# A change to a kernel

A Trainium2 kernel in raw Bass. Each change is traced through the code before it is run; then its result is given, and at the end why.

## The inputs

From the reference program:

~~~python
D_MODEL = 1024
BATCH = 1
SEQ = 512
DEPTH = 2
CHUNK = 64
N_META = 16
Q_BLOCK = 128
HEAD_DIM = 64
DIFF_WIDTH = D_MODEL // 2
FOX_WIDTH = D_MODEL - DIFF_WIDTH
DIFF_HEADS = DIFF_WIDTH // (2 * HEAD_DIM)
FOX_HEADS = FOX_WIDTH // HEAD_DIM
ROT_DIM = HEAD_DIM // 4
ROPE_THETA = 500000.0
RMS_EPS = 1e-6
SUBLN_EPS = 1e-5
COL_SIZES = (DIFF_WIDTH, DIFF_WIDTH, DIFF_WIDTH, DIFF_WIDTH,
             FOX_WIDTH, FOX_WIDTH, FOX_WIDTH, FOX_HEADS, FOX_WIDTH)
D_IN = 4 * DIFF_WIDTH + 4 * FOX_WIDTH + FOX_HEADS
DEPTH_2 = 1
MEM_LEN = 256
NSA_HEADS = 8
NSA_KV_HEADS = 2
NSA_GROUP = NSA_HEADS // NSA_KV_HEADS
SB_HEADS = 8
MIX_WIDTH = (NSA_HEADS + SB_HEADS) * HEAD_DIM
CMP_LEN = 32
CMP_STRIDE = 16
CMP_HIDDEN = 256
SEL_BLOCK = 64
SEL_TOPK = 16
WINDOW = 512
ROT_DIM_2 = HEAD_DIM // 4
MEM_HEADS = 4
D_FF = 2816
NORM_EPS = 1e-6
NEG = -1e30
FORCE_SCORE = 1e4
KV_W = NSA_KV_HEADS * HEAD_DIM
IN_COLS = sum(IN_SPLITS)
_drawn_inputs = setup_inputs
def setup_inputs(seed=0):
    out = dict(first_inputs(seed))
    for name, value in second_inputs(seed + 1).items():
        if name != "x":
            out[name + "_2"] = value
    return out
def setup_inputs(seed=0):
    import zlib
    import numpy as np
    out = dict(_drawn_inputs(seed))
    spreads = {}
    factors = {'forget_bias': 3.593,
     'subln_gain': 5.716,
     'nsa_q_norm_2': 8.0,
     'nsa_kc_norm_2': 8.0,
     'nsa_ks_norm_2': 8.0,
     'nsa_kw_norm_2': 8.0,
     'cmp_pos_k_2': 8.0,
     'cmp_pos_v_2': 3.254,
     'mem_x_norm_2': 8.0,
     'mem_kv_norm_2': 8.0,
     'mem_q_norm_2': 8.0,
     'mem_k_norm_2': 8.0,
     'ffn2_norm_2': 3.24}
    for name, (base, spread) in spreads.items():
        noise = np.random.default_rng([zlib.crc32(name.encode()), seed]).standard_normal(out[name].shape)
        drawn = base * np.exp(spread * noise) if base else spread * noise
        out[name] = __import__('jax').numpy.asarray(drawn.astype(out[name].dtype))
    for name, factor in factors.items():
        out[name] = (out[name] * factor).astype(out[name].dtype)
    return out
~~~

## The kernel

This version passes the check below. Parts that the changes do not touch are left out, as marked.

~~~python
import math
from contextlib import ExitStack
import numpy as np
import concourse.bass as bass
from concourse import mybir
F32 = mybir.dt.float32
F32R = mybir.dt.float32r
I32 = mybir.dt.int32
ALU = mybir.AluOpType
ACT = mybir.ActivationFunctionType
AX = mybir.AxisListType
D = 1024
T = 512
M = 16
L = M + T
# ... lines 16 to 18 left out
CW = 1056
# ... lines 20 to 59 left out
PART = {key: i for i, key in enumerate(k for k, _, s in CHUNKS if s)}
# ... lines 61 to 90 left out
        self.sem, self.n, self.at = sem, 0, Values()
# ... lines 92 to 111 left out
    def wait_ge(self, sem, value):
        if value > self.seen.get(sem, 0):
            self.e.wait_ge(sem, value)
            self.seen[sem] = value
def program(nc, wstream, wpairs, xT, memT, pos, const, param, out):
# ... lines 117 to 120 left out
    with ctx:
# ... lines 122 to 125 left out
        def sb(name, shape, dt=F32, at=None):
            return (at or ctx).enter_context(nc.sbuf_tensor(name, shape, dt))
        tile, rows, sums, rot = signal("tile"), signal("rows"), signal("sums"), signal("rot")
        score, flip, pv, turn, one_mm = signal("score"), signal("flip"), signal("pv"), signal("turn"), signal("one_mm")
        w_hi, x_hi, sq, a_out = signal("w_hi"), signal("x_hi"), signal("sq"), signal("a_out")
        prob, a_flip, a_end, a_one = signal("prob"), signal("a_flip"), signal("a_end"), signal("a_one")
        acc, x_norm, v_lo, v_out, roped = signal("acc"), signal("x_norm"), signal("v_lo"), signal("v_out"), signal("roped")
        peak, v_flip, mixed, v_end, v_one = signal("peak"), signal("v_flip"), signal("mixed"), signal("v_end"), signal("v_one")
        w_lo, x_lo, p_meta, p_one = signal("w_lo"), signal("x_lo"), signal("p_meta"), signal("p_one")
        s_hi, s_lo, w_sum = signal("s_hi"), signal("s_lo"), signal("w_sum")
        every = [s_hi, s_lo, w_sum, tile, rows, sums, rot, score, flip, pv, turn, one_mm, w_hi, x_hi, sq, a_out, prob, a_flip, a_end,
                 a_one, acc, x_norm, v_lo, v_out, roped, peak, v_flip, mixed, v_end, v_one, w_lo, x_lo, p_meta, p_one]
# ... lines 138 to 155 left out
        wh = [sb(f"wh{i}", [128, CW], F32R) for i in range(2)]
        wl = [sb(f"wl{i}", [128, CW], F32R) for i in range(2)]
# ... lines 158 to 168 left out
        rst = sb("rst", [128, L])
        tmpn = sb("tmpn", [128, 2, L])
# ... lines 171 to 173 left out
        osb, fin = tmpn, xb
        PS = ctx.enter_context(nc.psum_tensor("ps", [128, 8 * 512], F32))
# ... lines 176 to 197 left out
        LF = sb("LF", [128, 3, 40], at=one)
        one.close()
        mid = ExitStack()
        cs = sb("cs", [128, 2, T], at=mid)
        cos2, sin2 = cs[:, 0, :], cs[:, 1, :]
# ... lines 203 to 210 stand in the diff
        KSW = sb("KSW", [128, 2, 2, 2, T], F32R, at=nsa)
        VSW = sb("VSW", [128, 4, 256], at=nsa)
        Gt = sb("Gt", [128, 4, 24], at=nsa)
        KC = sb("KC", [128, 2, 32], at=nsa)
        VC = sb("VC", [128, 8, 64], at=nsa)
# ... lines 216 to 225 left out
        SPb = sb("SPb", [128, 2, 4, T], at=two)
        Ab = sb("Ab", [128, 2, 4, T], at=two)
        RT = sb("RT", [128, 2, T], at=two)
        two.close()
# ... lines 230 to 270 left out
        for i, (key, _, whole) in enumerate(CHUNKS):
            slot_user[i] = (whole, key)
        pair_raw = raw + rawx + [HF[:, 4 * T:6 * T], HF[:, 6 * T:8 * T], xs[:, :, :].rearrange("p a b -> p (a b)")]
        pair_wh, pair_wl = wh + whx, wl + wlx
# ... lines 275 to 299 left out
        def early_room(st):
            return [tile["wout", 1, 7]] if st == "ffn1" else [v_out["mo", 7], v_lo["ffn1", "act", 21],
# ... lines 302 to 348 left out
        def split_hi(e, on, p):
            if p >= len(PARTS):
                return
            c = CHUNK[PARTS[p]]
            n = CHUNKS[c][1]
            on.wait_ge(d_raw[c % 2], 16 * (c // 2 + 1))
            if p >= 2:
                on.wait_ge(*tile[PARTS[p - 2]])
            for s in half_handed(p):
                on.wait_ge(*s)
            e.activation(wh[p % 2][:, 0:n], raw[c % 2][:, 0:n], ACT.Copy).then_inc(*w_hi(p))
        def split_lo(e, on, p):
            if p >= len(PARTS):
                return
            c = CHUNK[PARTS[p]]
            n = CHUNKS[c][1]
            on.wait_ge(*w_hi[p])
            e.tensor_tensor(wl[p % 2][:, 0:n], raw[c % 2][:, 0:n], wh[p % 2][:, 0:n].bitcast(F32),
                            ALU.subtract).then_inc(*w_lo(p))
# ... lines 368 to 371 left out
        def split_lo_dve(e, on, p):
            c = CHUNK[PARTS[p]]
            on.wait_ge(*w_hi[p])
            e.tensor_tensor(wl[p % 2][:, 0:1024], raw[c % 2][:, 0:1024], wh[p % 2][:, 0:1024].bitcast(F32),
                            ALU.subtract).then_inc(*s_lo(*PARTS[p]))
# ... lines 377 to 380 left out
        def early_tile(e, on, key, o, n, x_hi_of, x_lo_of, src, between=None):
# ... lines 382 to 397 left out
        def feature_tile(e, on, key, o, n, c0, x, src=None, nk=KT, col=None, last=True):
# ... lines 399 to 431 left out
        def norm_pe(e, on, st, n, halves, k0, a0, extra=None):
# ... lines 433 to 441 left out
        def norm_act_scale(e, on, st, n, halves, k0, last, r):
            o = split_cols(PS[:, 512 * k0:512 * (k0 + halves)], halves, n // halves)
            on.wait_ge(*sums[st, last, halves - 1])
            e.activation(three(r, halves), o, ACT.Ln, bias=1e-6).then_inc(*a_one(st, "ln"))
            on.wait_ge(*a_one[st, "ln"])
            e.activation(r, r, ACT.Exp, scale=-0.5).then_inc(*a_one(st, "scale"))
        def gained_hi(e, on, st, k, src, gain, dh, *ready):
            for s in ready:
                on.wait_ge(*s)
            e.activation(dh, src, ACT.Copy, scale=gain).then_inc(*x_hi(st, k))
        def gained_lo(e, on, st, k, src, gain, dh, dl):
            on.wait_ge(*x_hi[st, k])
            e.scalar_tensor_tensor(dl, src, gain, dh.bitcast(F32), ALU.mult, ALU.subtract).then_inc(*v_lo(st, k))
        def turned_scale_pe(e, on, st, firsts, r, of=(0, 2, 4, 6)):
# ... lines 456 to 465 left out
        bank, turns = {}, {}
        def pair(key, of=(0, 2, 4, 6)):
# ... lines 468 to 542 left out
        def token_pe(e, on, v, l, ncols, x, firsts, until, src=None, of=tuple(range(8))):
# ... lines 544 to 629 left out
        def last_values_act(e, on, l):
            for i in (1, 3):
                on.wait_ge(*token_done("vb0", l, i, 5))
                on.wait_ge(*v_one["rt", "n%d" % l])
                e.activation(VB[:, i, 0:256], token_out("vb0", l, i, 256), ACT.Copy, scale=rT[:, i:i + 1]).then_inc(
# ... lines 635 to 643 left out
        def proj_act(e, on, l):
# ... lines 645 to 658 left out
            for c in range(2):
                v = "va%d" % c
                split_hi(e, on, PART[v, l, 0] + 2)
                for i in (1, 3):
                    on.wait_ge(*token_done(v, l, i, 5))
                    on.wait_ge(*v_one["rt", st])
                    e.activation(VA[:, i, 256 * c:256 * c + 256], token_out(v, l, i, 256), ACT.Copy,
                                 scale=rT[:, i:i + 1]).then_inc(*a_out(v, l, i))
# ... lines 667 to 674 left out
            for c in range(8):
# ... lines 676 to 679 left out
                e.activation(G[:, c, c0:c0 + n], G[:, c, c0:c0 + n], ACT.Silu).then_inc(*a_out(*key))
                if c == 0:
                    on.wait_ge(*v_one["scan", l])
                    e.activation(NCh[0:8, :], Pb1[0:8, 1, :], ACT.Copy).then_inc(*a_one("nch", l))
            e.preload_act_table_set(LN_EXP)
        def proj_dve(e, on, l):
# ... lines 686 to 688 left out
            for j, (kind, c) in enumerate(FEATS):
# ... lines 690 to 714 left out
                if j == 3:
                    turned_scale_dve(e, on, st, 5, rT)
                    on.wait_ge(*x_hi[st, KT - 1])
                    on.wait_ge(*v_lo[st, KT - 1])
# ... lines 719 to 744 left out
            e.scalar_tensor_tensor(b_, z_, 0.0, a_, ALU.min, ALU.subtract).then_inc(*v_one("forget", l))
# ... lines 746 to 758 left out
            e.tensor_tensor_scan(ncm, onesr, PS[0:8, 512 * b + 112:512 * b + 640], 0.0, ALU.mult,
                                 ALU.subtract).then_inc(*v_one("scan", l))
            gate(1)
            on.wait_ge(*a_one["nch", l])
            e.tensor_tensor(NCh[32:40, :], ncm, NCh[0:8, :].bitcast(F32), ALU.subtract).then_inc(*v_one("ncl", l))
# ... lines 764 to 774 left out
        def lambda_dve(e, on):
            for l in range(2):
                b = 8 * l
                on.wait_ge(*a_one["lam", l])
                e.tensor_tensor(small[:, b + 4:b + 5], small[:, b + 3:b + 4], small[:, b + 2:b + 3],
                                ALU.subtract).then_inc(*v_one("lam", l, 2))
# ... lines 781 to 815 left out
        class Plan:
# ... lines 817 to 874 left out
            def bank(self, u):
                wide = len(self.items[u].blocks) > 4
                return self.flip_banks[0 if wide else self.number[u] % len(self.flip_banks)]
        def begin_pe(e, on, plan, s):
            for u in plan.begin.get(s, []):
# ... lines 880 to 885 left out
                r.then_inc(*score(plan.name, u))
        def attention_pe(e, on, plan):
# ... lines 888 to 890 left out
            for s in range(plan.steps):
# ... lines 892 to 902 left out
                for u in plan.flips.get(s - 1, []):
# ... lines 904 to 909 left out
                    if u == plan.jobs[0] and plan.layer is not None:
                        on.wait_ge(*v_out["vb0", plan.layer, 4])
                        on.wait_ge(*a_out["vb0", plan.layer, 3])
# ... lines 913 to 921 left out
        def attention_act(e, on, plan):
            units, name = plan.units, plan.name
            for s in range(plan.steps):
# ... lines 925 to 940 left out
                for u in plan.flips.get(s, []):
                    if not plan.on_dve[u]:
# ... lines 943 to 946 left out
                        e.activation(plan.PT[i % 2][:, 0:n], PS[:, lo:lo + n], ACT.Copy).then_inc(*a_flip(name, u))
                for key, k in plan.ends.get(s, []):
                    end_act(e, on, plan, key, k)
        def attention_dve(e, on, plan):
            units, name = plan.units, plan.name
            def maximum(u):
                x = units[u]
                lo = 512 * x.banks[0] + x.o0
                on.wait_ge(*score[name, u])
# ... lines 956 to 960 left out
            for s in range(plan.steps):
# ... lines 962 to 976 left out
                if 0 <= u < len(units) and units[u].pair:
                    q0, q, n = units[u - 1].total[0], units[u].total[0], units[u].n
                    p0, p1 = plan.slot(u - 1)[:, 0:n], plan.slot(u)[:, 0:n]
# ... lines 980 to 983 left out
                    e.scalar_tensor_tensor(q, q, neglam[units[u].group[1]], q0, ALU.mult, ALU.mult).then_inc(
                        *v_one("ratio", name, u))
                    on.wait_ge(*v_one.now())
                    e.scalar_tensor_tensor(p0, p1, q, p0, ALU.mult, ALU.add).then_inc(*mixed(name, u))
# ... lines 988 to 1074 left out
        def end_act(e, on, plan, key, k):
# ... lines 1076 to 1098 left out
            elif (key[0], k) in (("diff", 5), ("fox", 2), ("mem", 2), ("nsa1", 5)):
# ... lines 1100 to 1107 left out
                e.activation(dh[:, t0:t0 + ntile, c0:c0 + nq], ending(f, ntile, nq), ACT.Copy).then_inc(*x_hi("ao", *key))
        def end_dve(e, on, plan, key, k):
# ... lines 1110 to 1124 left out
            if kind == "diff":
# ... lines 1126 to 1128 left out
                q0 = small[:, 52:56]
# ... lines 1130 to 1133 left out
                elif k == 2 and i >= 0:
                    e.reciprocal(q0, rs[:, i % 2, 0:8:2]).then_inc(*v_end(*key, "q0"))
                    on.wait_ge(*v_end.now())
                    e.tensor_tensor(ms, ms, q0, ALU.mult).then_inc(*v_end(*key, "ms1"))
                    on.wait_ge(*v_end.now())
                    e.tensor_tensor(ms, ms, q0, ALU.mult).then_inc(*v_end(*key, "ms"))
                elif k == 3:
                    on.wait_ge(*a_end[key + ("rms",)])
                    if i >= 0:
                        e.tensor_tensor(ms, ms, q0, ALU.mult).then_inc(*v_end(*key, "scale"))
# ... lines 1144 to 1194 left out
        def end_low(e, on, key, signal_):
# ... lines 1196 to 1201 left out
            e.tensor_tensor(dl[:, t0:t0 + ntile, c0:c0 + nq], ending(f, ntile, nq),
                            dh[:, t0:t0 + ntile, c0:c0 + nq].bitcast(F32), ALU.subtract).then_inc(*signal_("ao", *key))
        MS = Pb1[:, 3, 272:528]
        def meta_pe(e, on, key, k):
            _, kind, l = key
            Q, K, V, nh, hd = (QA, KA, VA, 4, 128) if kind == "diff" else (QB, KB, VB, 8, 64)
            if k == 0:
# ... lines 1209 to 1217 left out
                r.then_inc(*one_mm("meta", kind, l, "score"))
# ... lines 1219 to 1237 left out
        def meta_dve(e, on, key, k):
# ... lines 1239 to 1244 left out
            if k == 1:
                on.wait_ge(*one_mm["meta", kind, l, "score"])
# ... lines 1247 to 1250 left out
                e.tensor_tensor(P3, three(ps, 8), mx.unsqueeze(2).to_broadcast([16, 8, 16]), ALU.subtract).then_inc(
# ... lines 1252 to 1325 left out
        def residual_pe(e, on, name, x, n, c0, put, src=None):
# ... lines 1327 to 1356 left out
        def wout_act(e, on, l):
            n, c0 = shape(l, "out")
            st = "n1" if l == 0 else "fin"
            for c in range(KT):
# ... lines 1361 to 1365 left out
                if l:
                    dst = xb[:, c % 2, 0:T] if c else scratch[:, 3, 0:T]
                    if c > 2:
                        on.wait_ge(*acc["gain", c - 2])
                    e.activation(dst, src, ACT.Square, scale=P_("g_final", c, c + 1)).then_inc(*sq("gain", c))
        def wout_dve(e, on, l):
            n, c0 = shape(l, "out")
            st = "n1" if l == 0 else "fin"
            for c in range(KT):
# ... lines 1375 to 1377 left out
                dst = three(h[:, c, c0:c0 + n], halves)
                e.tensor_tensor(dst, dst, out_of(key, n), ALU.add).then_inc(*v_out(*key))
# ... lines 1380 to 1388 left out
        def parts_pool(e, on, first, last):
            for q in range(PART[first], PART[last] + 1):
                split_lo(e, on, q + 2)
# ... lines 1392 to 1403 left out
        def final_dve(e, on):
# ... lines 1405 to 1407 left out
            e.tensor_tensor(r2, PS[:, 512 * bank["gain"]:512 * bank["gain"] + T], r, ALU.mult).then_inc(*v_one("r2", 0))
# ... lines 1409 to 1430 left out
        def mixed_high(e, on, st, i):
            on.wait_ge(*x_norm[(st,) + MADE[i]])
            e.activation(mixed_rows(XSh, i), MIXED[i], ACT.Copy).then_inc(*x_hi(st, "x", i))
        def mixed_dve(e, on, st):
            r, _ = token_scale(st)
            def low(i):
                on.wait_ge(*x_norm[(st,) + MADE[i]])
                on.wait_ge(*x_hi[st, "x", i])
                e.tensor_tensor(mixed_rows(XSl, i), MIXED[i], mixed_rows(XSh, i).bitcast(F32), ALU.subtract).then_inc(
# ... lines 1440 to 1445 left out
            def turn_(i):
# ... lines 1447 to 1453 left out
                elif i == 4:
                    on.wait_ge(*x_norm[st, "t", 3])
                    on.wait_ge(*v_lo[st, "x", 1])
# ... lines 1457 to 1472 left out
        def pair_high(e, on, st, q):
# ... lines 1474 to 1478 left out
            e.activation(pair_wh[half_at(st, q)][:, 0:1024], src[:, 0:1024], ACT.Copy).then_inc(*s_hi(st, u, i))
        def pair_low(e, on, st, q):
# ... lines 1481 to 1484 left out
            e.tensor_tensor(pair_wl[s][:, 0:1024], src[:, 0:1024], pair_wh[s][:, 0:1024].bitcast(F32),
                            ALU.subtract).then_inc(*s_lo(st, u, i))
        def pair_sum(e, on, st, u, name):
            of = {role: pair_raw[s][:, 0:1024] for role, s in HOME[u].items()}
            if name == "a":
# ... lines 1490 to 1493 left out
                dst, x, y = of["a"], of["21"], of["22"]
            elif name == "c":
                on.wait_ge(*pair_loaded(st, u, "11"))
                on.wait_ge(*w_sum[st, "a", u])
                dst, x, y = of["21"], of["21"], of["11"]
            elif name == "b":
# ... lines 1500 to 1502 left out
                dst, x, y = of["11"], of["11"], of["a"]
            else:
# ... lines 1505 to 1507 left out
                dst, x, y = of["12"], of["12"], of["11"]
            e.tensor_tensor(dst, x, y, ALU.add).then_inc(*w_sum(st, name, u))
        def pairs_pe(e, on, st):
            for q in range(7 * PAIRS):
# ... lines 1512 to 1515 left out
                on.wait_ge(*v_lo[st, "x", i])
# ... lines 1517 to 1525 left out
        def pair_gates(e, on, st, u):
# ... lines 1527 to 1532 left out
            e.activation(three(gates_, 4), three(ends, 4)[:, :, 0:256], ACT.Silu).then_inc(*a_out(st, "pair", u))
        def pairs_act(e, on, st):
# ... lines 1535 to 1537 left out
            for q in range(n):
                u, i = q // 7, q % 7
                if i == 1:
                    if u:
                        on.wait_ge(*v_out[st, "two", u - 1])
                    on.wait_ge(*tile[st, "pair", u, 0])
                    e.activation(alone, pair_out(u, 0), ACT.Copy).then_inc(*a_out(st, "first", u))
# ... lines 1545 to 1548 left out
            for f in range(2):
                split_hi(e, on, PART[st + "k", f])
                act_high(e, on, st, f)
            pair_gates(e, on, st, PAIRS - 1)
        def pairs_dve(e, on, st):
            def add(name, u, dst, i, other, sign, *ready):
# ... lines 1555 to 1557 left out
                if sign > 0:
                    r = e.tensor_tensor(dst, pair_out(u, i), other, ALU.add)
                else:
                    r = e.scalar_tensor_tensor(dst, pair_out(u, i), -1.0, other, ALU.mult, ALU.subtract)
                r.then_inc(*v_out(st, name, u))
            def products(u):
                f = PLAIN + 2 * u
                on.wait_ge(*a_out[st, "pair", u])
# ... lines 1566 to 1570 left out
            for q in range(n):
# ... lines 1572 to 1578 left out
                if i == 3:
                    ready = [v_out[st, "hidden", u - 1]] if u else []
                    add("end11", u, END["end11"], 2, alone, 1, a_out[st, "first", u], *ready)
                if i == 4:
                    add("two", u, second, 3, alone, 1, v_out[st, "end11", u])
                    add("five", u, fifth, 1, second, 1, v_out[st, "two", u])
# ... lines 1585 to 1604 left out
        def act_high(e, on, st, f):
            on.wait_ge(*(tile[st, "pair", PAIRS - 1, f // 2] if f < OUTER else tile[st + "k", f - OUTER]))
            on.wait_ge(*act_made(st, f))
            e.activation(act_at(XSh, f), hidden(f), ACT.Copy).then_inc(*x_hi(st, "act", f))
        def act_low(e, on, st, f):
            on.wait_ge(*x_hi[st, "act", f])
            on.wait_ge(*act_made(st, f))
            e.tensor_tensor(act_at(XSl, f), hidden(f), act_at(XSh, f).bitcast(F32), ALU.subtract).then_inc(
                *v_lo(st, "act", f))
# ... lines 1614 to 1617 left out
        def ffn_pe(e, on, st):
            if st == "ffn2":
                next_pair(6)
            for f in range(PLAIN):
                ps = claim(on, pair((st, f)), 2, v_out[st, "up", f])
                for s, part in enumerate(("g", "u")):
# ... lines 1624 to 1630 left out
            for f in range(FT):
                on.wait_ge(*x_hi[st, "act", f])
                on.wait_ge(*v_lo[st, "act", f])
                if f < OUTER:
# ... lines 1635 to 1637 left out
                    for m in range(KT):
                        if f == 0:
                            outs[m] = claim(on, down_bank(m), 1, v_out[st, "d", m])
                        r = mm3(e, outs[m], wh[p % 2][:, 128 * m:128 * m + 128], wl[p % 2][:, 128 * m:128 * m + 128],
                                act_at(XSh, f), act_at(XSl, f), f == 0, False)
                    r.then_inc(*tile(st + "k", f))
            for m in range(KT):
# ... lines 1645 to 1647 left out
                for f in range(OUTER, FT):
                    w0 = 128 * (f - OUTER)
                    r = mm3(e, outs[m], wh[p % 2][:, w0:w0 + 128], wl[p % 2][:, w0:w0 + 128], act_at(XSh, f),
                            act_at(XSl, f), False, f == FT - 1)
                r.then_inc(*tile(st + "d", m))
        def ffn_act(e, on, st):
            split_hi(e, on, PART[st + "g", 0] + 2)
            if st == "ffn1":
# ... lines 1656 to 1663 stand in the diff
                on.wait_ge(*v_out[st, "gate", f])
                e.activation(xb[:, f % 2, 0:T], xb[:, f % 2, 0:T], ACT.Silu).then_inc(*a_out(st, "silu", f))
                mixed = ((0, 1), (2, 3), (5, 6), ())[f]
                if f:
                    for i in mixed[:1]:
                        mixed_high(e, on, st, i)
                if 0 < f < PLAIN - 1:
                    split_hi(e, on, PART[st + "u", f] + 2)
                if f + 2 < PLAIN:
                    split_hi(e, on, PART[st + "g", f + 1] + 2)
# ... lines 1674 to 1678 left out
            for f in range(OUTER):
                for g in acts_due(f):
                    act_high(e, on, st, g)
                split_hi(e, on, PART[st + "k", f] + 2)
                if st == "ffn1" and f == OUTER - 2:
                    rotary_act(e, on)
            for m in range(KT):
                split_hi(e, on, PART[st + "d", m] + 2)
# ... lines 1687 to 1691 left out
        def ffn_dve(e, on, st):
# ... lines 1693 to 1695 left out
            def scaled_out(f):
                b = bank[st, f]
# ... lines 1698 to 1703 left out
                e.tensor_tensor(tmpn[:, f % 2, 0:T], PS[:, 512 * b + 512:512 * b + 1024], r, ALU.mult).then_inc(
                    *v_out(st, "up", f))
            def product(f):
                on.wait_ge(*v_out[st, "up", f])
                on.wait_ge(*a_out[st, "silu", f])
                e.tensor_tensor(hidden(f), xb[:, f % 2, 0:T], tmpn[:, f % 2, 0:T], ALU.mult).then_inc(
# ... lines 1710 to 1745 left out
            for f in range(OUTER):
                for g in acts_due(f):
                    act_low(e, on, st, g)
                if st == "ffn1":
                    if f < KT:
                        on.wait_ge(*sq["gain", f])
                        e.scalar_tensor_tensor(h[:, f, M:L], h[:, f, M:L], P_("g_final", f, f + 1), rst[:, 0:T],
# ... lines 1753 to 1767 left out
        def ffn_pool(e, on, st):
            split_lo(e, on, PART[st + "g", 1])
            split_lo(e, on, PART[st + "u", 1])
# ... lines 1771 to 1814 left out
        MIX = [("nq", 0), ("qs", 0), ("nq", 1), ("qs", 1), ("nq", 2), ("qs", 2), ("nq", 3), ("qs", 3), ("nk", 0), ("nk", 1)]
        NORMED = [x for x in MIX if x[0][0] == "n"]
        SWAPS = [(kind, l, c) for l in range(2) for kind in ("dq", "dk") for c in range(4)]
        def hooks(j):
            found = [("rope", MIX[j - 3])] if 3 <= j < 13 and MIX[j - 3] in NORMED else []
            return found + ([("norm", MIX[j - 1])] if 1 <= j < 11 and MIX[j - 1] in NORMED else [])
# ... lines 1821 to 1837 left out
        def head_out_dve(e, on, key, r):
# ... lines 1839 to 1841 left out
            e.tensor_tensor(x_, PS[:, 512 * bank[key]:512 * bank[key] + n], r, ALU.mult).then_inc(*v_out(*key))
# ... lines 1843 to 1853 left out
        def head_norm_act(e, on, key):
            n, _, s = head_cols(key)
            b = bank[("norm",) + key]
# ... lines 1857 to 1880 left out
        def head_rope_dve(e, on, key):
# ... lines 1882 to 1884 left out
            if i:
                on.wait_ge(*a_out[NORMED[i - 1] + ("high", 1)])
# ... lines 1887 to 1892 left out
            b = bank[("rope",) + key]
# ... lines 1894 to 1896 left out
        def head_low_dve(e, on, key):
            u = scratch[:, 0, 0:head_cols(key)[0]]
            for g, (p0, p1, highs, lows) in enumerate(highs_lows(key)):
                on.wait_ge(*a_out[key + ("high", g)])
                on.wait_ge(*roped[key + ("add",)])
                for j, dst in enumerate(lows):
                    r = e.tensor_tensor(dst, u[p0:p1, :], highs[0].bitcast(F32), ALU.subtract)
            r.then_inc(*roped(*key, "low"))
        def head_rope_act(e, on, key):
            n, _, _ = head_cols(key)
            on.wait_ge(*roped[key + ("add",)])
            for g, (p0, p1, highs, lows) in enumerate(highs_lows(key)):
                for dst in highs:
                    r = e.activation(dst, scratch[p0:p1, 0, 0:n], ACT.Copy)
                r.then_inc(*a_out(*key, "high", g))
# ... lines 1912 to 1917 left out
        def hooks_dve(e, on, j, between=None):
            for what, key in hooks(j):
                if what == "norm":
                    head_norm_dve(e, on, key)
                else:
                    head_rope_dve(e, on, key)
# ... lines 1924 to 1929 stand in the diff
            x = normed("mix")
            for s in range(2):
                claim(on, pair(("kc", s), SINGLES), 1, v_out["kc", s])
                feature_tile(e, on, ("kc", s), out_of(("kc", s), T), T, M, x)
                if s == 0:
                    norm_pe(e, on, "mix", T, 1, pair("mix", SINGLES), SUMMED("mix"))
                else:
                    turned_scale_pe(e, on, "mix", [128 * i for i in range(4)], rst, SINGLES)
            for j, key in enumerate(MIX):
# ... lines 1939 to 1943 left out
            for v in range(3):
                for half in token_pe(e, on, "nv", v, 264, x, starts2, lambda i: (a_out["nv", v, i],), of=TOKENS):
# ... lines 1946 to 1949 left out
            for c in range(4):
                key = ("ks", c)
                claim(on, pair(key, SINGLES), 1, v_out[key])
                feature_tile(e, on, key, out_of(key, T), T, M, x)
        def mix_act(e, on):
            p = PART["kc", 0]
            norm_act_scale(e, on, "mix", T, 1, bank["mix"], 0, rst[:, 0:T])
            split_hi(e, on, p + 2)
            split_hi(e, on, p + 3)
            for j, key in enumerate(MIX):
                split_hi(e, on, PART[key] + 2)
                hooks_act(e, on, j)
# ... lines 1962 to 1967 stand in the diff
                    e.preload_act_table_set(LN_EXP)
            def gates_out(v, i):
                ps = token_out("nv", v, i, 264)
                on.wait_ge(*token_done("nv", v, i, 4))
                if v:
                    on.wait_ge(*v_out["nv", v, i])
                else:
                    on.wait_ge(*v_one["rt"])
                    e.activation(VSW[:, i, :], ps[:, 0:256], ACT.Copy, scale=rT[:, i:i + 1])
                e.activation(Gt[:, i, 8 * v:8 * v + 8], ps[:, 256:264], ACT.Exp, scale=rTneg[:, i:i + 1]).then_inc(
                    *a_out("nv", v, i))
            for v in range(3):
                for half in range(2):
                    j = 10 + 2 * v + half
                    split_hi(e, on, PART["nv", v, half] + 2)
                    hooks_act(e, on, j)
                    if j in KEYS_AT:
                        keys_act(e, on, KEYS_AT.index(j))
                    if half == 0:
                        for i in range(3):
                            gates_out(v, i)
# ... lines 1989 to 2001 stand in the diff
            for s in range(2):
                src, r = PS[:, 512 * bank["kc", s]:512 * bank["kc", s] + T], rst[:, 0:T]
                on.wait_ge(*tile["kc", s])
                if s:
                    on.wait_ge(*v_one["y", 0])
                for g, (a, b) in enumerate(((0, 64), (64, 128))):
                    e.tensor_tensor(X2[0:64, g, :], src[a:b, :], r[a:b, :], ALU.mult)
                    w = e.tensor_tensor(X2[64:128, g, 0:T - 1], src[a:b, 1:T], r[a:b, 1:T], ALU.mult)
                w.then_inc(*v_out("kc", s))
# ... lines 2011 to 2020 left out
            e.tensor_scalar(rTneg[:, 0:4], rT[:, 0:4], -1.0, None, ALU.mult, ALU.bypass).then_inc(*v_one("rt"))
            for j, key in enumerate(MIX):
                r = rst[:, 0:T]
                if j == 9:
# ... lines 2025 to 2038 stand in the diff
                    e.tensor_copy(hid[:, s, :, :], PS[:, 512 * HELD:512 * HELD + 1024].rearrange(
                        "p (a b) -> p a b", a=2)[:, :, 0:64]).then_inc(*v_one("hid", s))
                if j < 9:
                    hooks_dve(e, on, j)
            def values_out(v, i):
                src = token_out("nv", v, i, 256).rearrange("p (a b d) -> p a b d", a=2, b=2)
                on.wait_ge(*token_done("nv", v, i, 4))
                on.wait_ge(*v_one["zeros"])
# ... lines 2047 to 2061 left out
                if v:
                    values_out(v, 3)
            on.wait_ge(*a_out["nv", 2, 3])
            e.tensor_scalar(Gt[:, :, :], Gt[:, :, :], 1.0, None, ALU.add, ALU.bypass).then_inc(*v_one("gates", 0))
            on.wait_ge(*v_one.now())
# ... lines 2067 to 2079 stand in the diff
                claim(on, HELD, 2, v_one["hid", s])
            c = CHUNK["w1", t]
            ww = raw[c % 2]
            on.wait_ge(d_raw[c % 2], 16 * (c // 2 + 1))
            on.wait_ge(*v_one["y", s])
# ... lines 2085 to 2114 left out
        def keys_act(e, on, k):
            ps = PS[:, 512 * HELD:512 * HELD + 64]
            if k == 0:
                on.wait_ge(*one_mm["keys", 0])
                e.activation(x_, ps, ACT.Copy).then_inc(*a_one("keys", 0))
# ... lines 2120 to 2126 left out
        def keys_dve(e, on, k):
            ce = small[:, 64:192].rearrange("p (c h n) -> p c h n", c=2, h=2)
            if k == 0:
# ... lines 2130 to 2138 left out
                on.wait_ge(*v_one["zeros"])
# ... lines 2140 to 2146 left out
            else:
# ... lines 2148 to 2150 left out
                on.wait_ge(*a_out["nk", 1, "high", 1])
# ... lines 2152 to 2159 left out
                for g, (a, b) in enumerate(((0, 64), (64, 128))):
                    for a_, b_ in ((0, 64), (64, 128)):
                        r = e.tensor_copy(KC[a_:b_, g, :], kcx[a:b, 64 + 32 * g:96 + 32 * g])
                r.then_inc(*v_one("kc"))
        ONE_BANK = 7
        def compressed_pe(e, on, i, k):
            c0 = 128 * i
            if k == 0:
                ps = claim(on, ONE_BANK, 1, v_one["cmp", i, "sub"])
                on.wait_ge(d_cst2, 16)
                on.wait_ge(*v_one["kc"])
# ... lines 2171 to 2175 left out
                r.then_inc(*one_mm("cmp", i, "score"))
# ... lines 2177 to 2189 left out
        def compressed_act(e, on, i, k):
# ... lines 2191 to 2194 left out
            elif k == 5:
                on.wait_ge(*one_mm["cmp", i, "flip"])
                e.activation(scratch[:, 1, 0:256], ps[:, 0:256], ACT.Copy).then_inc(*a_one("cmp", i, "flip"))
            elif k == 7:
# ... lines 2199 to 2201 left out
                e.activation(OA[:, i % 2, :], ps, ACT.Copy).then_inc(*a_one("cmp", i, "out"))
        def compressed_dve(e, on, i, k):
# ... lines 2204 to 2207 left out
            if k == 1:
                on.wait_ge(*one_mm["cmp", i, "score"])
                e.tensor_reduce(mx, S3, AX.X, ALU.max).then_inc(*v_one("cmp", i, "max"))
            elif k == 2:
                on.wait_ge(*v_one["cmp", i, "max"])
                e.tensor_tensor(P3, S3, mx.unsqueeze(2).to_broadcast([128, 8, 32]), ALU.subtract).then_inc(
# ... lines 2214 to 2262 left out
        def nsa_plan():
            units, begins = [], []
            for i in range(4):
# ... lines 2266 to 2268 left out
                for br in range(2):
                    key, c0, n = ("nsa%d" % br, i), 128 * i, 128 * (i + 1)
                    for m in range(8):
# ... lines 2272 to 2276 left out
                        units.append(Unit(
                            terms=terms, n=n, o0=0, banks=(u % 3, 1),
                            ready=[(a_out, ("nk", 1, "high", 1)), (roped, ("nk", 1, "low")), (v_one, ("gates", 1))],
# ... lines 2280 to 2284 left out
            return Plan("nsa", units, [Pb2], PT2, (3, 4), [(tile, ("ks", 3))], begins)
# ... lines 2286 to 2290 left out
            k = SB.index((a, j))
            return PS[:, 512 * sb_bank(k):512 * sb_bank(k) + T - 128 * j]
        def sb_pe(e, on):
            def begin(k):
# ... lines 2295 to 2302 stand in the diff
            begin(1)
            end_pe(e, on, plans["nsa"], *plans["nsa"].held)
            for k in range(len(SB) + 3):
                if 2 <= k < len(SB) + 2:
                    a, j = SB[k - 2]
                    u, q0 = a % 2, 128 * j
                    n, ps = T - q0, sb_psum(a, j)
                    on.wait_ge(*v_out["sb", "sp", a, j])
                    r = e.matmul(ps, C("tri"), SPb[:, u, j, 0:n], start=False, stop=True, skip_group_check=True)
                    if j < 3:
                        on.wait_ge(*v_out["sb", "rt", a, j + 1])
                        r = e.matmul(ps[:, 128:n], C("negone"), RT[:, u, q0 + 128:T], start=False, stop=True,
# ... lines 2315 to 2318 left out
                if k >= 3 and SB[k - 3][1] == 0:
                    a = SB[k - 3][0]
                    u, t_ = a % 2, a // 2
                    if u == 0:
                        claim(on, 6 + t_ % 2, 1, a_out["sb", "out", t_])
                    o = PS[:, 512 * (6 + t_ % 2):512 * (7 + t_ % 2)]
                    on.wait_ge(*prob["sb", a, 0])
                    for j in range(4):
                        vt = VSB[:, j, t_, 2 * u:2 * u + 2, :]
# ... lines 2328 to 2330 left out
        def sb_act(e, on):
            for k in range(len(SB) + 3):
                if k < len(SB):
# ... lines 2334 to 2336 left out
                    e.activation(e_, e_, ACT.Exp).then_inc(*a_out("sb", "exp", a, j))
                    on.wait_ge(*a_out["sb", "exp", a, j])
                    e.activation(e_, e_, ACT.Ln, bias=1.0).then_inc(*a_out("sb", "ln", a, j))
# ... lines 2340 to 2343 left out
                if k >= 3 and SB[k - 3][1] == 0 and SB[k - 3][0] % 2:
                    a = SB[k - 3][0]
                    t_ = a // 2
                    f, before = place(("sb", t_))
                    on.wait_ge(*pv["sb", a])
                    on.wait_ge(*ao_lo(before))
                    e.activation(fin[:, f, 0:T], PS[:, 512 * (6 + t_ % 2):512 * (7 + t_ % 2)], ACT.Copy).then_inc(
# ... lines 2351 to 2356 stand in the diff
                    a, j = SB[k]
                    u, n = a % 2, T - 128 * j
                    o = sb_psum(a, j)
                    on.wait_ge(*score["sb", a, j])
                    if k == 0:
# ... lines 2362 to 2367 left out
                if 1 <= k < len(SB) + 1:
# ... lines 2369 to 2371 left out
                    on.wait_ge(*a_out["sb", "ln", a, j])
                    if a >= 2:
                        on.wait_ge(*one_mm["suffix", a - 2, 0])
                    e.tensor_tensor(sp, Ab[:, u, j, 0:n], sb_psum(a, j), ALU.max).then_inc(*v_out("sb", "sp", a, j))
                if 2 <= k < len(SB) + 2:
                    a, j = SB[k - 2]
                    u, q0 = a % 2, 128 * j
                    n = T - q0
# ... lines 2380 to 2384 left out
                        e.tensor_copy(RT[:, u, 384:512], sp).then_inc(*v_out("sb", "rt", a, 3))
                    elif j:
                        on.wait_ge(*one_mm["suffix", a, j])
                        on.wait_ge(*v_out["sb", "rt", a, j + 1])
                        e.tensor_copy(RT[:, u, q0:q0 + 128], sp[:, 0:128])
                        e.tensor_tensor(RT[:, u, q0 + 128:T], RT[:, u, q0 + 128:T], sp[:, 128:n], ALU.add).then_inc(
                            *v_out("sb", "rt", a, j))
        def sb_pool(e, on):
            for t_ in range(4):
                f, _ = place(("sb", t_))
# ... lines 2395 to 2400 stand in the diff
            for c in residual_pe(e, on, ("wout2",), mix_ao, T, M, lambda key: pair(key, SINGLES)):
                if c == 6:
                    norm_pe(e, on, "memkv", 256, 1, pair("memkv", SINGLES), [(3, acc["mem", 7])])
            for c in range(2):
                claim(on, pair(("mk", c), SINGLES), 1, v_out["mk", c])
# ... lines 2406 to 2415 left out
            for half in token_pe(e, on, "mv", 0, 256, normed("memkv"), [0, 128], lambda i: (a_out["mv", 0, i],),
# ... lines 2417 to 2421 left out
            def mo_cols(m, a, b, group):
                p, w = PART["mo", m // 4], 128 * (m % 4)
                hh, ll = wh[p % 2], wl[p % 2]
# ... lines 2425 to 2428 left out
                o = PS[:, 512 * bank["mo", m] + a:512 * bank["mo", m] + b]
# ... lines 2430 to 2445 left out
        def memory_act(e, on):
            for c in range(KT):
                split_hi(e, on, PART["wout2", c] + 2)
                gained_hi(e, on, "memx", c, h[:, c, M:L], P_("g_memx", c, c + 1), xmh[:, c, :], v_out["wout2", c])
                square(e, on, "memx", c, h[:, c, M:L], [v_out["wout2", c]], slot_free("memx", c, {0: [], 1: [], 2: []}))
                for k in (2 * c - 2, 2 * c - 1) if 1 <= c < 5 else ():
# ... lines 2452 to 2454 left out
                    dst = scratch[:, 3, 256:512] if k else scratch[:, 3, 0:256]
                    e.activation(dst, hm[:, k, :], ACT.Square).then_inc(*sq("mem", k))
                if c == 6:
                    norm_act_scale(e, on, "memkv", 256, 1, bank["memkv"], 0, rstm[:, :])
            for c in range(2):
                split_hi(e, on, PART["mk", c] + 2)
                head_square_act(e, on, ("mk", c), [sums["memkv", 0, 0]])
            norm_act_scale(e, on, "memx", T, 1, bank["memx"], 0, rst[:, 0:T])
            split_hi(e, on, PART["mq", 0] + 2)
# ... lines 2464 to 2466 left out
            split_hi(e, on, PART["mq", 1] + 2)
            head_norm_act(e, on, ("mq", 0))
            head_square_act(e, on, ("mq", 1), [sums["memx", 0, 0]])
            split_hi(e, on, PART["mv", 0, 0] + 2)
            head_norm_act(e, on, ("mq", 1))
            for i in range(2):
                on.wait_ge(*token_done("mv", 0, i, 2))
                on.wait_ge(*v_one["rt", "memkv"])
                e.activation(VM[:, i, :], token_out("mv", 0, i, 256), ACT.Copy, scale=rTm[:, i:i + 1]).then_inc(
                    *a_out("mv", 0, i))
            split_hi(e, on, PART["mv", 0, 1] + 2)
            attention_act(e, on, plans["mem"])
            for half in range(2):
                for m in range(4 * half, 4 * half + 4):
                    if m == 3:
                        split_hi(e, on, PART["mo", 0] + 2)
                    gained_hi(e, on, "ffn2", m, h[:, m, M:L], P_("g_ffn2", m, m + 1), xh[:, m, M:L], v_out["mo", m])
                    square(e, on, "ffn2", m, h[:, m, M:L], [], slot_free("ffn2", m, {0: [], 1: [], 2: []}))
            split_hi(e, on, PART["mo", 1] + 2)
        def memory_dve(e, on):
            on.wait_ge(*pv["sb", 7])
            e.memset(QM[:, :, :], 0.0).then_inc(*v_one("qm"))
            for c in range(KT):
                key = ("wout2", c)
                on.wait_ge(*tile[key])
                e.tensor_tensor(h[:, c, M:L], h[:, c, M:L], PS[:, 512 * bank[key]:512 * bank[key] + T], ALU.add).then_inc(
# ... lines 2493 to 2558 left out
        for t_ in range(4):
# ... lines 2560 to 2577 left out
        def scalar(e, on):
# ... lines 2579 to 2588 left out
            e.activation(maskR[:, :], xb[:, 0, 128:328], ACT.Copy).then_inc(*a_one("ident"))
# ... lines 2590 to 2599 left out
        def vector(e, on):
            e.memset(tmpn[:, 0, 0:128], 0.0).then_inc(*v_one("warm"))
# ... lines 2602 to 2652 left out
        def sync(e, on):
# ... lines 2654 to 2674 left out
            on.wait_ge(*a_out["sb", "out", 3])
# ... lines 2676 to 2756 left out
    at, out = 0, []
# ... lines 2758 to 2761 left out
def weights(a):
# ... lines 2763 to 2781 left out
    q, kc, vc, ks, vs, kw, vw, gt, qs, kk, vv = pieces_of(a["w_in_2"][0], (512,) + (128,) * 6 + (24, 512, 512, 512))
# ... lines 2783 to 2806 left out
    for st in ("ffn1", "ffn2"):
# ... lines 2808 to 2859 left out
~~~

## The check

Each version is built for the chip and then run in the instruction-level simulator with its race detector on. The run must end, and the outputs must be finite and agree with the reference within bounds. A version can fail by a data race, a semaphore race, a deadlock, NaN or inf, wrong values, a read of memory that it has not written, or a refusal by the build. The simulator fills memory that was never written with NaN and refuses most reads of bytes that still belong to an earlier tile.

## Change 1, to the kernel above

~~~diff
--- before.py
+++ after.py
@@ -203,8 +203,9 @@
         two = ExitStack()
         cst2 = sb("cst2", [128, NCONST - NC1], at=two)
         strictR = sb("strictR", [128, 128], F32R, at=two)[:, :]
-        QS = sb("QS", [128, 8, T], at=two)
-        KS = sb("KS", [128, 4, T], at=two)
+        QS = sb("QS", [128, 8, T], F32R, at=two)
+        KS = sb("KS", [128, 4, T], F32R, at=two)
+        KSL = sb("KSL", [128, 2, T], F32R, at=two)
         VSB = sb("VSB", [128, 4, 4, 4, 64], at=two)
         nsa = ExitStack()
         QN = sb("QN", [128, 8, T], F32R, at=nsa)
@@ -1656,8 +1657,8 @@
                 final_act(e, on)
                 split_hi(e, on, PART[st + "u", 0] + 2)
             else:
+                norm_act_scale(e, on, st, T, 1, bank[st], 0, rst[:, 0:T])
                 split_hi(e, on, PART[st + "u", 0] + 2)
-                norm_act_scale(e, on, st, T, 1, bank[st], 0, rst[:, 0:T])
             for f in range(PLAIN):
                 if f == PLAIN - 1:
                     pair_high(e, on, st, 0)
@@ -1924,6 +1925,34 @@
                     if between:
                         between()
                     head_low_dve(e, on, key)
+        def break_key(a):
+            if a < 4:
+                return KS[:, a, :]
+            return wh[PART["ks", a // 2] % 2][:, T * (a % 2):T * (a % 2) + T]
+        def break_key_low(c):
+            return KSL[:, c, :] if c < 2 else wl[PART["ks", c] % 2][:, 0:T]
+        def break_high_act(e, on, key):
+            kind, c = key
+            on.wait_ge(*v_out[key])
+            for g, (p0, p1) in enumerate(((0, 64), (64, 128))):
+                src = tmpn[p0:p1, c % 2, 0:T]
+                if kind == "qs":
+                    r = e.activation(QS[p0:p1, 2 * c + g, :], src, ACT.Copy)
+                else:
+                    e.activation(break_key(2 * c + g)[p0:p1], src, ACT.Copy)
+                    r = e.activation(break_key(2 * c + g)[64 - p0:128 - p0], src, ACT.Copy)
+            r.then_inc(*a_out(*key, "high"))
+        def break_low_dve(e, on, key):
+            kind, c = key
+            on.wait_ge(*a_out[key + ("high",)])
+            for g, (p0, p1) in enumerate(((0, 64), (64, 128))):
+                src = tmpn[p0:p1, c % 2, 0:T]
+                if kind == "qs":
+                    dst, high = QS[64 - p0:128 - p0, 2 * c + g, :], QS[p0:p1, 2 * c + g, :]
+                else:
+                    dst, high = break_key_low(c)[p0:p1], break_key(2 * c + g)[p0:p1]
+                r = e.tensor_tensor(dst, src, high.bitcast(F32), ALU.subtract)
+            r.then_inc(*v_lo(*key))
         KEYS_AT = (10, 11, 14)
         starts2 = [M + 128 * i for i in range(4)]
         def mix_pe(e, on):
@@ -1962,6 +1991,8 @@
                 if key in NORMED:
                     i = NORMED.index(key)
                     head_square_act(e, on, key, [x_norm[NORMED[i - 1]]] if i else [])
+                else:
+                    break_high_act(e, on, key)
                 if j == 7:
                     on.wait_ge(*v_one["hid", 1])
                     e.activation(hid[:, :, :, :], hid[:, :, :, :], ACT.Gelu_apprx_tanh).then_inc(*a_one("gelu"))
@@ -1989,13 +2020,12 @@
                 gates_out(v, 3)
             on.wait_ge(d_cst2, 16)
             e.activation(strictR, C("strictT"), ACT.Copy).then_inc(*a_one("strict"))
+            for c in range(2):
+                split_hi(e, on, PART["ks", c] + 2)
             for c in range(4):
-                split_hi(e, on, PART["ks", c] + 2)
+                break_high_act(e, on, ("ks", c))
         def mix_dve(e, on):
             on.wait_ge(*tile["ffn1d", 7])
-            for k in range(8):
-                a = 64 * (1 - k % 2)
-                e.memset(QS[a:a + 64, k, :], 0.0)
             e.memset(VC[:, :, :], 0.0)
             e.memset(VSB[:, :, :, :, :], 0.0).then_inc(*v_one("zeros"))
             on.wait_ge(*a_one["mix", "scale"])
@@ -2025,14 +2055,12 @@
                     hooks_dve(e, on, j, lambda: head_out_dve(e, on, key, r))
                 elif key in NORMED:
                     head_out_dve(e, on, key, r)
+                    if j and MIX[j - 1][0] == "qs":
+                        break_low_dve(e, on, MIX[j - 1])
                 else:
                     src, c = PS[:, 512 * bank[key]:512 * bank[key] + T], key[1]
                     on.wait_ge(*tile[key])
-                    on.wait_ge(*v_one["zeros"])
-                    for a in (0, 64):
-                        w = e.scalar_tensor_tensor(QS[a:a + 64, 2 * c + a // 64, :], src[a:a + 64, :], 0.125,
-                                                   r[a:a + 64, :], ALU.mult, ALU.mult)
-                    w.then_inc(*v_out(*key))
+                    e.scalar_tensor_tensor(tmpn[:, c % 2, 0:T], src, 0.125, r, ALU.mult, ALU.mult).then_inc(*v_out(*key))
                 if j in (3, 7):
                     s = j // 4
                     on.wait_ge(*tile["w1", j])
@@ -2067,13 +2095,16 @@
             e.reciprocal(Gt[:, :, :], Gt[:, :, :]).then_inc(*v_one("gates", 1))
             for c in range(4):
                 on.wait_ge(*tile["ks", c])
-                e.tensor_tensor(KS[:, c, :], PS[:, 512 * bank["ks", c]:512 * bank["ks", c] + T], rst[:, 0:T],
+                e.tensor_tensor(tmpn[:, c % 2, 0:T], PS[:, 512 * bank["ks", c]:512 * bank["ks", c] + T], rst[:, 0:T],
                                 ALU.mult).then_inc(*v_out("ks", c))
+                if c:
+                    break_low_dve(e, on, ("ks", c - 1))
+            break_low_dve(e, on, ("ks", 3))
         def mix_pool(e, on):
             on.wait_ge(*tile["ffn1d", 7])
             e.memset(Y[0][:, :, 64:66, :], 0.0)
             e.memset(Y[1][:, :, 64:66, :], 0.0).then_inc(*p_one("y"))
-            parts_pool(e, on, ("kc", 0), ("ks", 3))
+            parts_pool(e, on, ("kc", 0), ("ks", 1))
         def compress_pe(e, on, t):
             s, v, j0 = t // 4, t % 4 // 2, 4 * (t % 2)
             if t % 4 == 0:
@@ -2295,8 +2326,12 @@
                 a, j = SB[k]
                 q0 = 128 * j
                 ps = claim(on, sb_bank(k), 1, prob["sb", a, j])
-                on.wait_ge(*v_out["ks", 3])
-                e.matmul(ps[:, 0:T - q0], KS[:, a // 2, q0:q0 + 128], QS[:, a, q0:T], start=True, stop=False)
+                p0 = 64 * (a % 2)
+                on.wait_ge(*a_out["ks", 3, "high"])
+                on.wait_ge(*v_lo["ks", 3])
+                e.matmul(ps[:, 0:T - q0], break_key(a)[:, q0:q0 + 128], QS[:, a, q0:T], start=True, stop=False)
+                e.matmul(ps[:, 0:T - q0], break_key_low(a // 2)[p0:p0 + 64, q0:q0 + 128], QS[p0:p0 + 64, a, q0:T],
+                         start=False, stop=False)
                 on.wait_ge(*a_one["strict"])
                 e.matmul(ps[:, 0:128], identR[:, :], strictR, start=False, stop=True).then_inc(*score("sb", a, j))
             begin(0)
@@ -2351,6 +2386,9 @@
                         *a_out("sb", "out", t_))
                     on.wait_ge(*a_out.now())
                     e.activation(xh[:, 4 + t_, M:L], fin[:, f, 0:T], ACT.Copy).then_inc(*x_hi("ao", "sb", t_))
+                    if t_ >= 2:
+                        on.wait_ge(*score["sb", 2 * t_ + 1, 0])
+                        split_hi(e, on, PART["wout2", t_ - 2])
         def sb_dve(e, on):
             for k in range(len(SB) + 3):
                 if k < len(SB):
@@ -2395,6 +2433,8 @@
                 on.wait_ge(*x_hi["ao", "sb", t_])
                 e.tensor_tensor(xl[:, 4 + t_, M:L], fin[:, f, 0:T], xh[:, 4 + t_, M:L].bitcast(F32),
                                 ALU.subtract).then_inc(*x_lo("ao", "sb", t_))
+                if t_ >= 2:
+                    split_lo(e, on, PART["wout2", t_ - 2])
         def mix_ao(k):
             return [s["ao", "nsa1", 3] if k < 4 else s["ao", "sb", k - 4] for s in (x_hi, x_lo)]
         def memory_pe(e, on):
~~~

### Trace

**Step 1. The hunks.**
- Allocation: `QS` and `KS` become F32R. New `KSL` [128, 2, T] F32R at `two`, 4096 bytes per partition.
- `ffn_act`, else branch (ffn2): `norm_act_scale` moves ahead of `split_hi(PART[st + "u", 0] + 2)`.
- New `break_key`, `break_key_low`, `break_high_act`, `break_low_dve` over `QS`, `KS`, `KSL`, `wh`, `wl`, `tmpn`. New keys `a_out(kind, c, "high")` and `v_lo(kind, c)`.
- `mix_act`: `break_high_act` for qs in the MIX loop. The tail splits only ks0+2 and ks1+2, then takes four ks highs.
- `mix_dve`: the `QS` memset and the qs wait on `zeros` go. qs and ks results go to `tmpn[:, c % 2]`, with lows behind.
- `mix_pool`: parts end at `("ks", 1)`.
- `sb_pe`: three matmuls per score, with new waits.
- `sb_act` and `sb_pool`: the wout2 0 and 1 splits run at t_ = 2 and 3.

**Step 2. Is the score still the full product?** For a = 5, c = 2 and g = 1. `break_high_act` puts q high in `QS[64:128, 5]`, and the low goes to `QS[64 - p0:128 - p0]` = `QS[0:64, 5]`. Key high goes into both halves of `break_key(5)`. The 128-row matmul gives Khigh·Qhigh + Khigh·Qlow. The second takes `break_key_low(2)[64:128]` with `QS[64:128, 5]`, which is Klow·Qhigh. `break_low_dve` wrote that key low at p0 = 64. Only low times low is missing, and 0.125 is applied once in the DVE instruction. For a = 0, p0 = 0 and the halves swap roles consistently. All 128 rows of `QS[:, a]` are now written, so dropping the zero memset leaves no unwritten bytes.

**Step 3. `tmpn` through the MIX loop.** j = 1 (qs0) writes `tmpn[0]`. j = 2 (nq1) runs `break_low_dve(qs0)`, which waits for `a_out[qs,0,high]`. j = 3 writes `tmpn[1]`, j = 4 takes its low, and j = 5 rewrites `tmpn[0]`. The ACT reads of qs0 were waited for at j = 2, and the DVE's own reads precede on its strict FIFO. At j = 8 the branch is `key in NORMED` and `MIX[7]` is qs3, so the last low happens. j = 9 takes the other branch but `MIX[8]` is nk, so none is lost. The low's DVE read of a DVE write is covered: ACT waited on `v_out[key]`, and DVE waited on ACT.

**Step 4. Can ACT and DVE lock here?** ACT at j = 1 waits `v_out[qs,0]`, which DVE gives before `hooks_dve(1)`. It needs `tile[qs0]`, which ACT's preceding `split_hi(PART[key] + 2)` already needed through `tile[PARTS[p - 2]]`. DVE at j = 2 waits for that ACT high, whose input it has already signalled. At j = 7 ACT takes the high before `v_one["hid", 1]`, and DVE gives `v_out` before `hid`. No cycle shows.

**Step 5. The ks tail.** ACT: `split_hi` of ks2 waits `tile[ks0]`, of ks3 `tile[ks1]`, then highs 0 to 3. DVE: c = 0 writes `tmpn[0]`. c = 1 writes `tmpn[1]`, then low 0 waits on high 0. c = 2 rewrites `tmpn[0]` only after low 0. The last low waits high 3. `tile[ks1]` does not depend on low 0, since bank release is `v_out[key]`, given at the `tmpn` write. `osb` is the same buffer as `tmpn`, but later DVE work starts behind the last low, whose wait covers ACT's last `tmpn` read.

**Step 6. `wh` and `wl` as key stores.** Heads 4 and 5 go in `wh[PART["ks",2] % 2]`, columns 0 to 1023 of 1056. The write follows `v_out[ks,2]`, which follows `tile[ks,2]`: PE has read both weight halves, and Pool's `split_lo` that read `wh` had to finish for that tile's `wl`. The wl slot is written by DVE behind the same tile. ks3 is likewise in the other slot. The old ks2+2 and ks3+2 splits, wout2 0 and 1, would have overwritten them, and the shortened loop removes exactly those. Pool's `parts_pool` to `("ks",1)` ends at low of ks3, so lows match highs.

**Step 7. When do the slots come back?** At t_ = 2 ACT waits `score["sb", 5, 0]`, then splits wout2 0 into the slot of heads 4 and 5. The score increment is on the strict matmul behind the low matmul. The Trainium skill's TensorE page states that matmuls start and complete in program order, so both key reads are done. The SB list is unprinted, but `SB[k - 3][1] == 0` ends a head, so j = 0 is a head's last. At t_ = 3 it is `score["sb", 7, 0]`. Pool's `split_lo` waits `w_hi[p]`, behind that same wait, so the `wl` overwrite is ordered as well. `memory_act` continues with wout2 0 + 2, so each part is split once and in order.

**Step 8. Does deferring starve the weight DMA?** The loads of wout2 2 and 3 wait until the end of the break attention. Only chunks behind them are delayed, and sb needs `d_cst2`, which ACT waited for before the old wout2 split; it cannot be queued behind that load. The sync lines are mostly unprinted; nothing printed shows a cycle.

**Step 9. `begin` waits.** `a_out["ks",3,"high"]` covers all earlier ACT highs, and `v_lo["ks",3]` all DVE lows, qs included, as each counter rises on one in-order engine. Are the bank's row tiles a hazard? The 64-row matmul sits between two 128-row matmuls that need its row group. The full-array matmuls overlap no row group freely, and the page's concurrency is only for differing groups. `start=True` on the first clears the bits, and the rest add.

**Step 10. Operand legality.** `break_low_dve` inputs both start at p0, so the quadrants agree; only the output crosses. The qs `scalar_tensor_tensor` has one PSUM input. High and low are written as F32R by their producers, as `wh` and `wl` are, and the subtract reads the high through `bitcast(F32)`. One-index slices such as `break_key(...)[p0:p1]` rely on ordinary AP slicing.

**Step 11. Space.** `KSL` adds 4 KiB to `two`, and the total cannot be formed from the printed lines. Keeping four heads in `wh` instead of a larger `KS` limits the growth.

**Step 12. The ffn2 swap.** ACT now waits for `sums["ffn2", ...]` before splitting u1. This locks only if PE issues that norm behind a tile needing u1. g1's split stays ahead. The placing lies in unprinted lines of `ffn_pe`. DVE's `scaled_out(0)` needs the scale, which favours a norm near f = 0, but this stays open.

**Step 13. Weighing.** No fault was found on the printed path. The riskiest new access is the wout2 overwrite of `wh`/`wl` holding keys, closed by `on.wait_ge(*score["sb", 2 * t_ + 1, 0])`. What remains is the hidden norm placement (deadlock) and the space for 4 KiB (refusal). A pass is expected.

Verdict before the run: it passes the check (chance of passing: 81 in 100).

### Result

The version failed with a data race.

~~~text
RaceCondition: Single-core race (core 0)
WRITE(tmpn) without proper synchronization with prior op READ(tmpn) which is DVE instruction #1061, but this WRITE is only synchronized with DVE instructions through #1059.
Prior Instruction I-17925 : DVE TensorTensor wait:S[s_a_out]>=79 out=[dt.float32r@KSL_set:[[1024, 64], [1, 512]]] in=[dt.float32@tmpn_set:[[1056, 64], [1, 512]], dt.float32@KS_set:[[2048, 64], [1, 512]]] op=AluOpType.subtract 
Current Instruction I-17928 : DVE TensorTensor wait:S[s_tile]>=202 out=[dt.float32@tmpn_set:[[1056, 128], [1, 512]]] in=[dt.float32@ps_set+512:[[4096, 128], [1, 512]], dt.float32@rst_set:[[528, 128], [1, 512]]] op=AluOpType.mult  update:S[s_v_out]++1
~~~

## Trying a fix

The prior instruction, I-17925, waits `s_a_out` >= 79 and reads `tmpn` and `KS` into `KSL`, all at offset 0: `break_low_dve(("ks", 0))`, g = 0, DVE #1061. The current one, I-17928, waits only `s_tile` >= 202 and writes `tmpn` at offset 0: the new `tmpn[:, c % 2, 0:T]` line at c = 2. DVE's newest known completion, #1059, fits the c = 0 write that ACT's high waited for; c = 1 would be #1060. Steps 3 and 5 took queue order for completion. The overwrite must wait for the low two chunks back, `v_lo["ks", c - 2]`, which also serves c = 3. The qs line reuses `tmpn` likewise at j = 5 and 7; likely left-out hook waits cover it, yet it gets the same wait.

~~~diff
--- before.py
+++ after.py
@@ -2061,4 +2061,6 @@
                     src, c = PS[:, 512 * bank[key]:512 * bank[key] + T], key[1]
                     on.wait_ge(*tile[key])
+                    if c > 1:
+                        on.wait_ge(*v_lo["qs", c - 2])
                     e.scalar_tensor_tensor(tmpn[:, c % 2, 0:T], src, 0.125, r, ALU.mult, ALU.mult).then_inc(*v_out(*key))
                 if j in (3, 7):
@@ -2096,4 +2098,6 @@
             for c in range(4):
                 on.wait_ge(*tile["ks", c])
+                if c > 1:
+                    on.wait_ge(*v_lo["ks", c - 2])
                 e.tensor_tensor(tmpn[:, c % 2, 0:T], PS[:, 512 * bank["ks", c]:512 * bank["ks", c] + T], rst[:, 0:T],
                                 ALU.mult).then_inc(*v_out("ks", c))
~~~

Each low's increment sits on its g = 1 instruction, behind g = 0 on the same in-order engine, so the wait covers both reads of `tmpn`. The low is issued before the wait in every case, so no cycle arises, and no count or space total changes. For ks 0 and 1, the printed `v_one.now()` wait behind the gates covers the qs lows. A later fault may still be hidden: the key stores in `wh`, the early wout2 splits, or the ffn2 norm order. Chance of passing: 77 in 100.

The patched version passed the check.

The run confirms that the reported race is gone and that it hid no other fault the check finds; the patched version was not run on a chip. The ks wait makes the order that the message found missing and keeps the whole change. No run tested the qs wait alone; that left-out hook waits already cover that reuse is a guess.

## Why change 1 failed

The deciding rule comes from the checker's message: queue order on DVE alone does not order an overwrite after an earlier DVE read of the same bytes. Before the change these lines needed no such wait. The ks product went once into its own `KS[:, c, :]` and the qs product into its own rows of `QS`, with no low reading a shared slot behind it.

On a chip, the Vector page's model says I-17928 is held. The preceding g = 1 low reads SBUF from partition 64, while I-17928 reads `rst` from partition 0. A held instruction starts only after all earlier Vector instructions finish, so by that model only the checker objects.

The trace in hindsight. Step 5 is the one that failed: "c = 2 rewrites `tmpn[0]` only after low 0" quoted no wait on `v_lo`, and the failing loop prints none. Inside the loop, the only waits before the c = 2 write are those on `tile["ks", c]` and on the ACT high of ks 0.

Step 3 made the same assumption for qs, "the DVE's own reads precede on its strict FIFO". The message does not name that pair, and whether other waits order it was not run separately. Step 5 ended the same way, with "later DVE work starts behind the last low". Step 13 inherited the error: it found no fault on the printed path and left only a deadlock and the space open, while the race lay in printed lines. The patched version passed with neither of those two showing.

The printed code showed the discipline needed. `end_dve` puts `on.wait_ge(*v_end.now())` between dependent DVE instructions, and `mix_dve` has `on.wait_ge(*v_one.now())` before the reciprocal of `Gt`. Listing the waits between the read of `tmpn[:, 0]` and its next write would have shown none that reaches the lows.

To carry over. When a change makes a two-slot buffer both written and read on the same engine, here DVE, find for each rewrite a wait or an explicit drain that covers that engine's own last read of the slot; under this check, queue order on DVE alone does not count.
